# A change to a kernel

A Trainium2 kernel in raw Bass. Each change is traced through the code before it is run; then its result is given, and at the end why.

## The inputs

From the reference program:

~~~python
D_MODEL = 1024
BATCH = 1
SEQ = 256
DEPTH = 2
DEC_BATCH = 8
DEC_SEQ = 4
PAST_LEN = 1024
PAGE_SIZE = 128
HG_HEADS = 4
HG_DIM = 128
HG_WIDTH = HG_HEADS * HG_DIM
SSM_HEADS = 8
SSM_HEAD_DIM = 64
SSM_WIDTH = SSM_HEADS * SSM_HEAD_DIM
SSM_GROUPS = 2
SSM_STATE = 128
SSM_CONV = 4
SSM_CONV_DIM = SSM_WIDTH + 2 * SSM_GROUPS * SSM_STATE
ATT_WINDOWS = (128, 512, 2048)
ATT_DILATIONS = (1, 4, 16)
ATT_N_GROUPS = 3
ATT_HEADS = 4
ATT_HEAD_DIM = 64
ATT_WIDTH = ATT_HEADS * ATT_HEAD_DIM
ATT_KEYS = 128
ATT_BLOCK = 128
ATT_SCALE = ATT_HEAD_DIM ** -0.5
SCAN_CHUNK = 64
OFF_HG = 0
OFF_SSM = OFF_HG + 4 * HG_WIDTH
OFF_ATT = OFF_SSM + SSM_WIDTH + SSM_CONV_DIM + SSM_HEADS
OFF_GATE = OFF_ATT + ATT_N_GROUPS * 3 * ATT_WIDTH
N_IN = OFF_GATE + 3 * D_MODEL
D_FF = 11 * D_MODEL // 4
N_EXPERTS = 8
TOP_K = 2
D_FF_EXPERT = 7 * D_MODEL // 2
N_DENSE = (DEPTH + 1) // 2
N_MOE = DEPTH // 2
EPS = 1e-6
kernel_name = 'hybrid_hgrn2_ssd_dilated_decoder_step'
~~~

The reference program's inputs, by name, type and shape:

~~~text
x_prompt: float32 [1, 256, 1024]
x_sample: float32 [8, 4, 1024]
state_hgrn: float32 [2, 8, 4, 128, 128]
state_ssm: float32 [2, 8, 8, 64, 128]
state_conv: float32 [2, 8, 3, 1024]
cache_kv_w128: float32 [2, 8, 128, 2, 4, 64]
cache_kv_w512: float32 [2, 8, 512, 2, 4, 64]
cache_kv_w2048: float32 [2, 8, 1024, 2, 4, 64]
w_in: float32 [2, 1024, 8968]
mix_norm: float32 [2, 1024]
hgrn_lb_logits: float32 [2, 512]
hgrn_norm: float32 [2, 128]
ssm_conv_w: float32 [2, 4, 1024]
ssm_conv_b: float32 [2, 1024]
ssm_dt_bias: float32 [2, 8]
ssm_a_log: float32 [2, 8]
ssm_d: float32 [2, 8]
ssm_norm: float32 [2, 512]
att_q_norm: float32 [2, 3, 64]
att_k_norm: float32 [2, 3, 64]
w_out_hgrn: float32 [2, 512, 1024]
w_out_ssm: float32 [2, 512, 1024]
w_out_att: float32 [2, 256, 1024]
w_o: float32 [2, 1024, 1024]
ffn_norm: float32 [2, 1024]
w_ffn_up: float32 [1, 1024, 5632]
w_ffn_down: float32 [1, 2816, 1024]
w_router: float32 [1, 1024, 8]
w_moe_up: float32 [1, 8, 1024, 7168]
w_moe_down: float32 [1, 8, 3584, 1024]
~~~

## The kernel

This version passes the check below. Parts that the changes do not touch are left out, as marked.

~~~python
from contextlib import ExitStack
import concourse.bass as bass
from concourse import mybir
F32 = mybir.dt.float32
I32 = mybir.dt.int32
U32 = mybir.dt.uint32
ALU = mybir.AluOpType
ACT = mybir.ActivationFunctionType
AX = mybir.AxisListType
P = 128
D = 1024
KT = D // P
# ... lines 13 to 15 left out
DEPTH = 2
HH, SH, AH = 4, 8, 4
AG = 3
# ... lines 19 to 31 left out
N_IN = OFF_ATT + AG * 3 * 256 + 3 * D
BLK = [(0, 128), (128, 128), (256, 32)]
# ... lines 34 to 53 left out
NKEY = 128 + 4 * 128 + 4 * 64 + AG * TS
# ... lines 55 to 72 left out
def hybrid_decoder(nc, x_prompt, x_sample, state_hgrn, state_ssm, state_conv, cache_kv_w128, cache_kv_w512,
# ... lines 74 to 79 left out
    with ctx:
        def sb(name, shape, dt=F32):
            return ctx.enter_context(nc.sbuf_tensor(name, shape, dt))
        def sem(name):
            return ctx.enter_context(nc.semaphore(name))
# ... lines 85 to 89 left out
        xT = sb("xT", [P, KT, T])
# ... lines 91 to 94 left out
        def view(base, at, *shape):
            n = 1
            for s in shape:
                n *= s
            v = base[:, at:at + n]
            if len(shape) == 2:
                v = v.rearrange("p (a b) -> p a b", a=shape[0])
            elif len(shape) == 3:
                v = v.rearrange("p (a b c) -> p a b c", a=shape[0], b=shape[1])
# ... lines 104 to 156 left out
        kvtok = view(arena, 0, 3, AG, 512)
# ... lines 158 to 161 left out
        qxz = view(arena, 14592, AG, 4, P)
        kv_rows = view(small, 0, NKEY)
        qxs = view(small, NKEY, AG, 4, 32)
# ... lines 165 to 167 left out
        pTn = view(arena, 9216 + 9 * P, AG, P)
        om = [view(over, 2304 + 512 * i, 2, 256) for i in range(2)]
        assert 14592 + AG * 4 * P == 16128 and NKEY + AG * P <= 1400
# ... lines 171 to 177 left out
        xrow = [xT[:, :, :].rearrange("p k t -> p (k t)")[:, D * b:D * b + D] for b in range(2)]
# ... lines 179 to 204 left out
        rcount = arena[0:1, 10308:10312]
        wr = view(arena, 10768, KT, NEXP)
        rounds = arena[0:1, 10312:10313].bitcast(I32)
        rstd = arena[:, 10836:10836 + T]
        assert 10836 + T <= MOE0
        sc = [view(arena, 16128, 1, 384), view(arena, 16512, 2, 384)]
        PT = [view(arena, 17280, 1, 384), view(arena, 17664, 2, 384)]
        ident = sb("ident", [P, P])
        ones = sb("ones", [P, P])
        pairs = sb("pairs", [P, P])
        lmask = sb("lmask", [P, 7, P])
        causal = sb("causal", [P, P])
        scausal = sb("scausal", [TS, DB, DS])
        seqm = sb("seqm", [TS, DB])
        halfm = sb("halfm", [P, DB // 2])
        fourth = sb("fourth", [P, SH])
        own_row = sb("own_row", [P, 2, 4 * DS])
        amask = sb("amask", [P, 2, 3 * P])
        smask = sb("smask", [P, P])
        rmask = sb("rmask", [P, DS])
        nmask = sb("nmask", [P, AG * TS])
        hmask = sb("hmask", [P, 2 * AH])
        tmask = sb("tmask", [P, 2 * DS])
        reset = sb("reset", [P, T])
        iota = sb("iota", [P, P])
        steps = sb("steps", [P, 5 * T])
        dts = steps[0:SH, :].rearrange("p (i t) -> p i t", i=5)
        hg = [view(arena, 2688, TT, KT, 32), view(steps, 0, TT, KT, 32)]
        last_cols = [view(arena, 10368, T), view(arena, 10368 + T, T), view(steps, KT * CAP, T)]
        kb_far = [v[:, 5:7, :] for v in whole] + [view(steps, 0, 2, 256), view(over, 1280, 2, 256)]
        vecs = sb("vecs", [P, DEPTH, V_N])
        lb = sb("lb", [P, DEPTH, 2, 4])
        hv = sb("hv", [SH, DEPTH, 3])
        wdt = sb("wdt", [P, KT, SH])
        dskip = sb("dskip", [P, DEPTH, 4])
        ep = sb("ep", [P, 4, TS])
        col = sb("col", [P, 40])
        eps = sb("eps", [P, 1])
        lbe = sb("lbe", [P, DEPTH, 4])
        bank = [ctx.enter_context(nc.psum_tensor(f"bank{i}", [P, 512], F32)) for i in range(8)]
        signals = {name: sem(name) for name in PER | FFN_PER}
        raised = dict.fromkeys(PER | FFN_PER, 0)
        def at(name, L, k=1):
            return signals[name], L * PER[name] + k
        def at_norm(name, L, which, k=1):
            if which == 0:
                return at(name, L, k)
            return signals[FFN_NAME[name]], k
        def norm_signal(name, which):
            return FFN_NAME[name] if which else name
        FFN_NAME = dict(x_gained="f_gained", x_squared="f_squared", x_summed="f_summed", rstd_ready="f_rstd", h_ready="f_ready")
        def up(name):
            raised[name] += 1
            return signals[name], 1
        bank_filled = [sem(f"bank_filled{i}") for i in range(8)]
        bank_drained = [sem(f"bank_drained{i}") for i in range(8)]
        slab_in = [sem(f"slab_in{i}") for i in range(RING)]
        st_out = sem("st_out")
        ident_ready, consts_ready, vecs_in, x_in = map(sem, ("ident_ready", "consts_ready", "vecs_in", "x_in"))
        lb_ready, wdt_in, cstate_in, stored = map(sem, ("lb_ready", "wdt_in", "cstate_in", "stored"))
        s0_in = [sem(f"s0_in{i}") for i in range(2)]
        h0_in = [sem(f"h0_in{i}") for i in range(2)]
        conv_out, kv_out = [0] * DEPTH, [0] * DEPTH
        up_exp, a_ready, lb_exp = map(
            sem, ("up_exp", "a_ready", "lb_exp"))
        stores = [0]
        k_in = [sem(f"k_in{i}") for i in range(8)]
        k_used, om_used = sem("k_used"), sem("om_used")
        act_order, dve_order, pool_order = sem("act_order"), sem("dve_order"), sem("pool_order")
        jobs, fills = {}, [0] * 8
        def job(key, b):
            assert key not in jobs, key
            jobs[key] = (b, fills[b])
            fills[b] += 1
        acc_n = [0]
        def acc_job(key):
            job(key, 5 + acc_n[0] % 3)
            acc_n[0] += 1
        def level_banks(i):
            return (0, 1, 2) if i % 2 == 0 else (3, 4, 2)
        def level_end(L, i):
            return ("lvl", L, i, 0 if i == 7 else 2 if LEVELS[i] < DS else 1)
        def out_beside_scores(n):
            return [(0, n)] + [(1, n // 2)] * (n % 2)
        def plan_mixer(L):
            job(("norm", L, 0), 0)
            for t in range(N_PROJ):
                acc_job(("proj", L, t))
                if t == AT_VTOK:
                    for b in range(3):
                        job(("vtok", L, b), 1 + b)
                    job(("cstate", L), 4)
                if t == AT_DT:
                    acc_job(("dt", L))
                if t == AT_DT + 2:
                    acc_job(("dt_sum", L))
                i = (t - AT_LEVEL) // 2
                if t % 2 == AT_LEVEL % 2 and 0 <= i < 8:
                    b = level_banks(i)
                    job(("lvl", L, i, 0), b[0])
                    if i < 7:
                        job(("lvl", L, i, 1), b[1])
                    if LEVELS[i] < DS:
                        job(("lvl", L, i, 2), b[2])
                if t == AT_SAME:
                    for k in range(3):
                        job(("lvl", L, "same", k), (3, 4, 2)[k])
                if t == AT_KD:
                    for b in range(3):
                        job(("kdtok", L, b), b)
                if t == AT_CTAIL:
                    job(("ctail", L, 0), 4)
                    job(("ctail", L, 1), 0)
                if t == AT_HG_ST:
                    job(("hg_st", L), 3)
                if t in AT_HEAD:
                    h = AT_HEAD.index(t)
# ... lines 322 to 364 left out
            for g in range(AG):
# ... lines 366 to 393 left out
            for m in range(KT):
                acc_job(("wo", L, m))
                if L == DEPTH - 1 and m % 4 == 0:
                    for b in range(3):
                        job(("htok", b, m // 4), b)
                if L == DEPTH - 1 and m == 0:
# ... lines 400 to 408 left out
        for b in range(3):
            job(("xin", b, 0), 2 * b % 4)
            job(("xin", b, 1), 2 * b % 4 + 1)
        for L in range(DEPTH):
            job(("vecs", L), 4)
        for L in range(DEPTH):
            job(("dskip", L), 4)
        for L in range(DEPTH):
# ... lines 417 to 423 left out
        def filled(key):
            b, n = jobs[key]
            return bank_filled[b], n + 1
        def drained(key):
            b, n = jobs[key]
            return bank_drained[b], n + 1
        def psum(key):
            return bank[jobs[key][0]]
# ... lines 432 to 455 left out
        def plan_slabs(L):
# ... lines 457 to 460 left out
            for br, w in enumerate((w_out_hgrn, w_out_ssm)):
# ... lines 462 to 473 left out
        for L in range(DEPTH):
# ... lines 475 to 489 left out
        loop_signals = {name: sem(name) for name in LOOP}
        loop_raised = dict.fromkeys(LOOP, 0)
        (w_router_in, rounds_ready, dve_loop, top_apart, top_exp, chosen_ready, router_x, router_sq, token_rstd) = map(
            sem, ("w_router_in", "rounds_ready", "dve_loop", "top_apart", "top_exp", "chosen_ready", "router_x",
                  "router_sq", "token_rstd"))
        (x_seeded, tok_half0, tok_half1, slots_ready, x_scattered, x_here, y_out, y_added, out_stored,
         wait_passed) = map(
            sem, ("x_seeded", "tok_half0", "tok_half1", "slots_ready", "x_scattered", "x_here", "y_out", "y_added",
                  "out_stored", "wait_passed"))
        router_summed = sem("router_summed")
        tok_scaled, picked, gathered, first_here, row_turned, last_picked, last_turned, last_copied, last_rows = map(
            sem, ("tok_scaled", "picked", "gathered", "first_here", "row_turned", "last_picked", "last_turned",
                  "last_copied", "last_rows"))
        rows_back = sem("rows_back")
# ... lines 504 to 522 left out
        slab_here = [sem(f"slab_here{i}") for i in range(MRING)]
        done_after = {}
        for i, part in enumerate(eslabs):
# ... lines 526 to 535 left out
        def _(sp):
            issued = [0]
            def weights_until(n_end):
                for n in range(issued[0], n_end):
                    if n >= RING:
                        sp.wait_ge(*filled(last_use[n - RING]))
                    for c0, src in slabs[n]:
                        k, w = src.shape[1], src.shape[2]
# ... lines 544 to 563 left out
            for b, (t0, n) in enumerate(BLK):
                src = x_prompt[0, t0:t0 + n, :] if t0 < TP else x_sample.rearrange("b i d -> (b i) d")
                sp.dma_start(arena[0:n, b * D:(b + 1) * D], src).then_inc(x_in, 16)
            for L in range(DEPTH):
# ... lines 568 to 628 left out
                sp.wait_ge(*filled(("kvtok", L, AG - 1, 2)))
# ... lines 630 to 643 left out
                for g, dst in enumerate((p_kv128, p_kv512, p_kv2048)):
# ... lines 645 to 649 left out
                for g, dst in enumerate((s_kv128, s_kv512, s_kv2048)):
# ... lines 651 to 657 left out
            sp.wait_ge(*filled(("oT", DEPTH - 1)))
# ... lines 659 to 663 left out
            with sp.Fori(0, end) as r:
                for e in range(NEXP):
                    it = expert(r, e)
                    for n, (kind, k0, nk) in enumerate(eslabs):
# ... lines 668 to 680 left out
                for b, (t0, n) in enumerate(BLK):
# ... lines 682 to 685 left out
            sp.wait_ge(st_out, 16 * 2 * DEPTH)
            for i in range(2):
                sp.wait_ge(s0_in[i], 16 * 4 * DEPTH)
                sp.wait_ge(h0_in[i], 16 * 4 * DEPTH)
        @block.gpsimd
        def _(pool):
# ... lines 692 to 701 left out
            gp.affine_select(out=ident[:, :], in_=ident[:, :], compare_op=ALU.not_equal, fill=1.0, base=0,
                             pattern=[[-1, P]], channel_multiplier=1).then_inc(ident_ready, 1)
            pool.wait_ge(ident_ready, 1)
# ... lines 705 to 710 left out
            for i, h in enumerate(LEVELS[:7]):
# ... lines 712 to 750 left out
            gp.iota(cI, pattern=[[1, TS]], base=0, channel_multiplier=0).then_inc(consts_ready, 1)
            for L in range(DEPTH):
# ... lines 753 to 813 left out
            with pool.Fori(0, end) as r:
# ... lines 815 to 817 left out
                for b, (t0, n) in enumerate(BLK):
# ... lines 819 to 825 left out
                for b, (t0, n) in enumerate(BLK):
# ... lines 827 to 829 left out
        def _(pe):
# ... lines 831 to 844 left out
            def turn(out, in_):
                k, m = in_.shape
# ... lines 847 to 879 left out
            def proj_slab(L, keys, nk, src):
                w = take_slab(nk, P * len(keys))
                for i, key in enumerate(keys):
# ... lines 883 to 888 left out
            def token_rows(key, src, blk, tiles, fourfold=True):
                t0, n = BLK[blk]
                acc = open_bank(key)
                for i, m in enumerate(tiles):
# ... lines 893 to 1020 left out
            def dt_rows(L):
                acc = open_bank(("tokc", L))
                pe.wait_ge(*at("dt_ready", L))
                for b, (t0, n) in enumerate(BLK):
                    for i, r in enumerate((2, 0, 4)):
# ... lines 1026 to 1057 left out
            def ssd_y(L, j):
# ... lines 1059 to 1064 left out
                for i, (c0, c1, n, b, w0) in enumerate(parts):
# ... lines 1066 to 1178 left out
            def kv_rows_of(L):
                pe.wait_ge(*at("qk_ready", L, AG))
                for g in range(AG):
                    for b in range(3):
                        run(token_rows(("kvtok", L, g, b), att, b, [*heads_of(g, 2, 2), *heads_of(g, 4, 2)], False))
            def scores(L, n, k):
# ... lines 1185 to 1187 left out
                for g in range(AG):
# ... lines 1189 to 1191 left out
            def turn_weights(L, n, k):
# ... lines 1193 to 1195 left out
                for g in range(AG):
                    ins = turn(acc[:, P * g:P * g + P], sc[n % 2][:, k, P * g:P * g + P])
                close_bank(ins, ("pt", L, n, k))
            def weigh(L, n):
# ... lines 1200 to 1203 left out
                for k in range(tb + 1):
# ... lines 1205 to 1208 left out
                    for g in range(AG):
# ... lines 1210 to 1228 left out
            def sample_scores(L, pair):
# ... lines 1230 to 1251 left out
                if pair == 3:
                    for g in range(AG):
# ... lines 1254 to 1259 left out
            def sample_weights(L):
# ... lines 1261 to 1270 left out
                for g in range(AG):
# ... lines 1272 to 1278 left out
            def sample_new_values(L):
                oT = open_bank(("oT", L))
                pe.wait_ge(*drained(("pS", L, 1)))
                for p in range(2):
                    for g in range(AG):
# ... lines 1284 to 1324 left out
            def skip_columns():
                for L in range(DEPTH):
                    acc = open_bank(("dskip", L))
                    for j in range(4):
                        for e in range(2):
                            ins = put(acc[64 * e:64 * e + 64, j:j + 1], row_to(2 * j + e, 64), hv[:, L, 2:3])
                    close_bank(ins, ("dskip", L))
            def mixer(L):
                for t in range(N_PROJ):
                    run(proj_tile(L, t))
                    if t == 0:
                        pe.wait_ge(consts_ready, 1)
# ... lines 1337 to 1389 left out
                if L == DEPTH - 1:
# ... lines 1391 to 1393 left out
                for s in range(NS_WO):
                    w = take_slab(KT, 256)
                    for i in range(2):
# ... lines 1397 to 1403 left out
                        if L == DEPTH - 1 and s == 0 and i == 0:
                            pe.sem_inc(loop_signals["m_slab"], 2)
                        m = 2 * s + i
                        if L == DEPTH - 1 and m > 0:
                            router_tile(m - 1)
                    n_slab[0] += 1
                if L == DEPTH - 1:
                    router_tile(KT - 1)
            def router_tile(m):
                if m == 0:
                    pe.wait_ge(w_router_in, 16)
                    open_bank(("logits", 0))
                acc = psum(("logits", 0))
                pe.wait_ge(router_x, m + 1)
                for b, (t0, n) in enumerate(BLK):
                    ins = put(acc[0:n, 8 * b:8 * b + 8], hT[:, m, t0:t0 + n], wr[:, m, :], m == 0 and b == 0,
                              m == KT - 1 and b == 2)
                if m == KT - 1:
                    close_bank(ins, ("logits", 0))
                for b, (t0, n) in enumerate(BLK):
                    key = ("htok", b, m // 4)
                    rows = open_bank(key) if m % 4 == 0 else psum(key)
                    ins = turn(rows[0:n, P * (m % 4):P * (m % 4) + P], hT[:, m, t0:t0 + n])
                    if m % 4 == 3:
                        close_bank(ins, key)
            def dense(L):
                for s in range(NS_DUP):
                    w = take_slab(2 * KT, P)
                    for t in range(2):
                        key = ("up", L, s, t)
                        acc = open_bank(key)
                        src = xg if s == 0 else hT
                        for k in range(KT):
                            if s == 0 and t == 0:
                                pe.wait_ge(*at_norm("x_gained", L, 1, k + 1))
                            if s == 1 and t == 0:
                                pe.wait_ge(*at_norm("h_ready", L, 1, k + 1))
                            ins = put(acc[:, 0:T], w[:, KT * t + k, :], src[:, k, :], k == 0, k == KT - 1)
                        close_bank(ins, key)
                        if s == 0 and t == 0:
                            mean_over_features(L, 1)
                    n_slab[0] += 1
                h = NDT // 2
                for m in range(KT):
                    acc = open_bank(("down", L, m))
                    for half in range(2):
                        w = take_slab(h, P)
                        for k in range(h):
                            if m == 0:
                                pe.wait_ge(*drained(("up", L, half * h + k, 1)))
                            ins = put(acc[:, 0:T], w[:, k, :], ff[:, half * h + k, :],
                                      half == 0 and k == 0, half == 1 and k == h - 1)
                        n_slab[0] += 1
                    close_bank(ins, ("down", L, m))
            pe.wait_ge(ident_ready, 1)
            pe.wait_ge(x_in, 48)
            for b, (t0, n) in enumerate(BLK):
                for k in range(2):
                    acc = open_bank(("xin", b, k))
                    for i in range(4):
                        m = 4 * k + i
                        ins = turn(acc[:, P * i:P * i + n], arena[0:n, b * D + P * m:b * D + P * m + P])
                    close_bank(ins, ("xin", b, k))
            pe.wait_ge(vecs_in, 16 * 14 * DEPTH)
            for L in range(DEPTH):
                acc = open_bank(("vecs", L))
                ins = turn(acc[:, 0:V_N], arena[0:V_N, 3 * D + P * L:3 * D + P * L + P])
                close_bank(ins, ("vecs", L))
            for L in range(DEPTH):
                mixer(L)
                if L == 0:
                    dense(L)
            def turn_rows(b):
                t0, n = BLK[b]
                for k in range(2):
                    acc = open_bank(("xrow", b, k))
                    for i in range(4):
                        ins = turn(acc[0:n, P * i:P * i + P], xT[:, 4 * k + i, t0:t0 + n])
                    close_bank(ins, ("xrow", b, k))
            sums = open_bank(("sums", 0))
            pe.wait_ge(router_summed, KT - 1)
            for b, (t0, n) in enumerate(BLK):
                ins = put(sums[0:n, b:b + 1], xsq[:, 0, t0:t0 + n], ones[:, 0:1], b == 0, b == 2)
            close_bank(ins, ("sums", 0))
            pe.wait_ge(*drained(("wo", 1, KT - 1)))
            pe.sem_inc(loop_signals["m_slab"], LOOP["m_slab"] - 18)
            turn_rows(0)
            turn_rows(1)
            acc = open_bank(("rank", 0))
            pe.wait_ge(chosen_ready, 1)
            for b, (t0, n) in enumerate(BLK):
                for c in range(b + 1):
                    rows = P if c < b else n
                    to = ones[0:P, 0:n] if c < b else causal[0:n, 0:n]
                    put(acc[0:n, 8 * b:8 * b + 8], to, chosen[0:rows, c, :], b == 0, False)
            for b, (t0, n) in enumerate(BLK):
                ins = put(acc[0:1, 32:32 + NEXP], ones[0:n, 0:1], chosen[0:n, b, :], False, b == 2)
            close_bank(ins, ("rank", 0))
            turn_rows(2)
            pe.wait_ge(*drained(("htok", 2, 1)))
            pe.wait_ge(*drained(("rank", 0)))
            gate_bank, up_bank, y_bank = (0, 1, 2), (3, 4, 5), (6, 7)
            first_bank = (2, 4)
            end = pe.alloc_register("pe_rounds")
            with pe.Fori(0, end) as r:
                pe.wait_ge(tok_half0, 3)
                pe.wait_ge(tok_half1, 3)
                pe.wait_ge(picked, 3 * r + 3)
                for k in range(KT):
                    for b, (t0, n) in enumerate(BLK):
                        for q in range(4):
                            ins = put(bank[first_bank[k // 4]][32 * q:32 * q + 32, CAP * (k % 4):CAP * (k % 4) + CAP],
                                      htokv[0:n, b, q, 32 * k:32 * k + 32], first_pick[0:n, b, :], b == 0, b == 2)
                    if k % 4 == 3:
                        ins.then_inc(gathered, 1)
                for b in range(3):
                    for k in range(2):
                        pe.wait_ge(*drained(("xrow", b, k)))
                for e in range(NEXP):
                    it = expert(r, e)
                    def turn_last(b):
                        for tb, (t0, nt) in enumerate(BLK):
# ... lines 1526 to 1586 left out
                for tb, (t0, nt) in enumerate(BLK):
# ... lines 1588 to 1599 left out
        def _(act):
# ... lines 1601 to 1611 left out
            def empty(ins, key):
                ins.then_inc(bank_drained[jobs[key][0]], 1)
                act.wait_ge(*drained(key))
            def fn(out, in_, f, **kw):
                return nc.scalar.activation(out, in_, f, **kw)
            def copy_out(out, key, src):
                act.wait_ge(*filled(key))
                empty(fn(out, src, ACT.Copy), key)
            def halve_out(out, key, src):
                act.wait_ge(*filled(key))
                empty(fn(out, src, ACT.Copy, scale=0.5), key)
            def features_mean(L, which):
                for m in range(KT):
# ... lines 1625 to 1628 left out
                    say_norm(fn(hT[:, m, :], xT[:, m, :], ACT.Square), "x_squared", L, which, m + 1)
                act.wait_ge(consts_ready, 1)
# ... lines 1631 to 1669 left out
            def conv_tails(L):
                for k in range(2):
                    key = ("ctail", L, k)
                    act.wait_ge(*filled(key))
                    step(fn(crows[0:3, 512 * k:512 * k + 512], psum(key)[0:3, :], ACT.Copy))
                    empty(fn(crows[32:56, 512 * k:512 * k + 512], psum(key)[32:56, :], ACT.Copy), key)
# ... lines 1676 to 1683 left out
            def dt_rows(L):
                key = ("tokc", L)
                act.wait_ge(*filled(key))
                empty(fn(tokc.rearrange("p a b c -> p (a b c)"), psum(key)[:, 0:72], ACT.Copy), key)
# ... lines 1688 to 1719 left out
            def attention(L):
                act.wait_ge(*at("ssm_done", L))
                for g in range(AG):
                    for b, (t0, n) in enumerate(BLK):
# ... lines 1724 to 1758 left out
                step(fn(pT0, psum(key)[:, 0:P], ACT.Copy))
                empty(fn(pTn[0:TS].rearrange("p a r -> p (a r)"), psum(key)[0:TS, P:512], ACT.Copy), key)
                key = ("pS", L, 2)
                copy_out(pT2.rearrange("p a r -> p (a r)"), key, psum(key)[:, 0:2 * P])
            def first_factors():
                for L in range(DEPTH):
                    key = ("dskip", L)
                    copy_out(dskip[:, L, :], key, psum(key)[:, 0:4])
                for L in range(DEPTH):
                    ins = fn(hv[:, L, 1:2], hv[:, L, 1:2], ACT.Exp)
# ... lines 1769 to 1774 left out
            def mixer(L):
# ... lines 1776 to 1780 left out
                for t in range(N_PROJ):
# ... lines 1782 to 1798 left out
                    elif t < 28:
                        act.wait_ge(*filled(key))
                        step(fn(xpad[:, t - 20, TAIL:PADW], psum(key)[:, 0:TP], ACT.Copy))
                        v = xpad[:, t - 20, PADW:PADT].rearrange("p (b c) -> p b c", b=DB)[:, :, TAIL:TAIL + DS]
                        empty(fn(v, tail4(psum(key)[:, TP:T]), ACT.Copy), key)
# ... lines 1804 to 1835 left out
                        decayed_keys(L)
                        dt_log(L)
                    if t == AT_CTAIL:
                        conv_tails(L)
                    if t == AT_HG_ST:
                        hgrn_prompt_state(L)
                        dt_exp(L)
                        act.wait_ge(*at("conv_done", L))
                        say(fn(cve[:, :, 0:CW], cv[:, :, 0:CW], ACT.Tanh), "conv_exp", L)
                    if t == AT_TOKC:
                        dt_rows(L)
                    if t == AT_HG_MEAN - 1:
                        hgrn_squares(L)
                    if t == AT_HG_MEAN:
                        hgrn_rstd(L)
                    if t in AT_QK:
                        qk_rstd(L, AT_QK.index(t))
                    if t + 1 in AT_QK:
                        qk_squares(L, AT_QK.index(t + 1))
                    if t == AT_BTOK:
                        ssd_b_rows(L)
                    if t == AT_SSM_ST:
                        copy_out(ssm_st, ("ssm_st", L), psum(("ssm_st", L))[:, :])
                    if t in AT_STATE:
                        j = AT_STATE.index(t)
                        for k in range(2):
                            hkey = ("h0T", L, j, k)
                            copy_out(h0T[j % 2][:, 4 * k:4 * k + 4, :].rearrange("n b p -> n (b p)"), hkey,
                                     psum(hkey)[:, :])
                    if t == AT_SSM_MEAN - 1:
                        ssd_squares(L)
                    if t == AT_SSM_MEAN:
                        ssd_rstd(L)
                attention(L)
            def dense(L):
                features_mean(L, 1)
                for s in range(NS_DUP):
                    key = ("up", L, s, 0)
                    e = ffe[s % 4]
                    if s >= 3:
                        act.wait_ge(*drained(("up", L, max(s - 4, 0), 1)))
                    if s == 0:
                        act.wait_ge(*drained(("up", L, 0, 0)))
                        fn(ffe[3], e, ACT.Tanh, scale=0.5).then_inc(up_exp, 1)
                        continue
                    act.wait_ge(*filled(key))
                    fn(e, psum(key)[:, 0:T], ACT.Tanh, scale=0.5).then_inc(up_exp, 1)
            for L in range(DEPTH):
                vr = arena[:, 3 * D + P * L:3 * D + P * L + P]
                rows = [(V_MIX, mix_norm[L].rearrange("(a p) -> a p", p=P)),
                        (V_FFN, ffn_norm[L].rearrange("(a p) -> a p", p=P)),
                        (V_CW, ssm_conv_w[L].rearrange("j (a p) -> (j a) p", p=P)),
                        (V_CB, ssm_conv_b[L].rearrange("(a p) -> a p", p=P)),
                        (V_SN, ssm_norm[L].rearrange("(a p) -> a p", p=P)),
                        (V_HN, hgrn_norm[L:L + 1, :]),
                        (V_LB, hgrn_lb_logits[L].rearrange("(a p) -> a p", p=P))]
                for r, src in rows:
                    act.dma_start(vr[r:r + src.shape[0], :], src).then_inc(vecs_in, 16)
                for r, src in ((V_QN, att_q_norm[L]), (V_KN, att_k_norm[L])):
                    for e in range(2):
# ... lines 1896 to 1907 stand in the diff
                step(fn(vecs[:, L, 0:V_CW], psum(key)[:, 0:V_CW], ACT.Copy))
                step(fn(vecs[:, L, V_CW:V_SN], psum(key)[:, V_CW:V_SN], ACT.Copy, scale=0.5))
                empty(fn(vecs[:, L, V_SN:V_N], psum(key)[:, V_SN:V_N], ACT.Copy), key)
            for L in range(DEPTH):
                mixer(L)
                if L == 0:
                    dense(L)
            def token_copies(half):
                for b, (t0, n) in enumerate(BLK):
                    key = ("htok", b, half)
                    act.wait_ge(*filled(key))
                    out = htokv[0:n, b, :, P * half:P * half + P].rearrange("t g (k f) -> t k g f", k=4)
                    src = psum(key)[0:n, :].rearrange("t (k g f) -> t k g f", k=4, g=4)
                    ins = fn(out, src, ACT.Copy)
                    ins.then_inc((tok_half0, tok_half1)[half], 1)
                    act.wait_ge((tok_half0, tok_half1)[half], b + 1)
                    act.sem_inc(bank_drained[jobs[key][0]], 1)
            for m in range(KT):
                act.wait_ge(*drained(("wo", 1, m)))
                ins = fn(xsq[:, m, :], xT[:, m, :], ACT.Square)
                ins.then_inc(router_sq, 1)
                act.wait_ge(router_sq, m + 1)
                if m == 5:
                    token_copies(0)
            step(fn(t_ln[:, 0:1], eps[:, :], ACT.Ln))
            key = ("sums", 0)
            act.wait_ge(*filled(key))
            step(fn(t_ln[:, 0:2], psum(key)[:, 0:2], ACT.Ln, scale=1.0 / D, bias=eps[:, :]))
            empty(fn(t_ln[0:TS, 2:3], psum(key)[0:TS, 2:3], ACT.Ln, scale=1.0 / D, bias=eps[0:TS, :]), key)
            ins = fn(t_rstd, t_ln, ACT.Exp, scale=-0.5)
            ins.then_inc(token_rstd, 1)
            token_copies(1)
            act.wait_ge(token_rstd, 1)
            act.wait_ge(top_apart, 1)
            ins = fn(rw[:, 0, :], rw[:, 0, :], ACT.Exp)
            ins.then_inc(top_exp, 1)
            act.wait_ge(top_exp, 1)
            act.wait_ge(*filled(("xrow", 2, 1)))
            for b, (t0, n) in enumerate(BLK):
                for k in range(2):
                    key = ("xrow", b, k)
                    copy_out(xrow[b][0:n, 512 * k:512 * k + 512], key, psum(key)[0:n, :])
            advance(act, "m_exp", "m_y")
            end = act.alloc_register("act_rounds")
            def load_rows(e):
                for q, src in enumerate(slots_of(xslots, e)):
                    act.dma_start(hraw[32 * q:32 * q + 32, :].rearrange("p (b c) -> p b c", b=TT), src).then_inc(x_here, 16)
            def store_rows(e):
                for q, dst in enumerate(slots_of(yslots, e)):
                    act.dma_start(dst, yb[32 * q:32 * q + 32, :, :]).then_inc(y_out, 16)
            with act.Fori(0, end) as r:
                for i in range(2):
                    act.wait_ge(gathered, 2 * r + i + 1)
                    fn(hg[0][:, :, 4 * i:4 * i + 4, :].rearrange("p f k t -> p k f t"),
                       bank[(2, 4)[i]][:, 0:4 * CAP].rearrange("p (k f t) -> p k f t", k=4, f=TT), ACT.Copy
                       ).then_inc(first_here, 1)
                for b, (t0, n) in enumerate(BLK):
                    fn(htok[0:n, b, :], htok[0:n, b, :], ACT.Copy, scale=pick_scale[0:n, b:b + 1]).then_inc(tok_scaled, 1)
                act.wait_ge(tok_scaled, 3 * r + 3)
                act.sem_inc(wait_passed, 1)
                act.wait_ge(x_scattered, 96 * (r + 1))
                load_rows(1)
                for e in range(NEXP):
# ... lines 1971 to 1981 left out
                    if e == NEXP - 1:
                        for b in range(TT):
                            act.wait_ge(last_turned, 3 * r + b + 1)
                            fn(last_cols[b], bank[6 + b % 2][:, 0:T], ACT.Copy).then_inc(last_copied, 1)
# ... lines 1986 to 1990 left out
                    fn(yf[:, 0:512], bank[6][:, :], ACT.Copy).then_inc(*lup("m_y"))
                    fn(yf[:, 512:768], bank[7][:, 0:256], ACT.Copy).then_inc(*lup("m_y"))
# ... lines 1993 to 1997 left out
        def _(dve):
# ... lines 1999 to 2007 left out
            def empty(ins, key):
                ins.then_inc(bank_drained[jobs[key][0]], 1)
                dve.wait_ge(*drained(key))
# ... lines 2011 to 2018 left out
            def gain(L, which, m):
                v = (V_FFN if which else V_MIX) + m
                ins = ve.tensor_scalar(xg[:, m, :], xT[:, m, :], vecs[:, L, v:v + 1], None, ALU.mult)
# ... lines 2022 to 2031 left out
            def normalise(L, which):
                dve.wait_ge(*at_norm("rstd_ready", L, which))
                v = V_MIX if which == 0 else V_FFN
                for m in range(KT):
                    ins = ve.scalar_tensor_tensor(hT[:, m, :], xT[:, m, :], vecs[:, L, v + m:v + m + 1], rstd,
# ... lines 2037 to 2077 left out
            def level_mask(L, i):
# ... lines 2079 to 2084 left out
                for b, a in enumerate((a00, a11, aS)):
# ... lines 2086 to 2175 left out
            def dt_start(L):
                dve.wait_ge(*drained(("dt_sum", L)))
                step(ve.tensor_scalar(u, yall[0:SH, 9, :], hv[:, L, 0:1], None, ALU.add))
                say(ve.scalar_tensor_tensor(dt_tmp, u, -1.0, u, ALU.mult, ALU.min), "dt_neg", L)
            def dt_sums(L):
# ... lines 2181 to 2183 left out
                step(ve.tensor_scalar(cum, u, hv[:, L, 1:2], -1.0, ALU.mult, ALU.mult))
# ... lines 2185 to 2259 left out
            def sample_queries(L):
                step(ve.memset(qxs, 0.0))
                step(ve.memset(qxz, 0.0))
                for p in range(2):
                    for e in range(2):
                        r = slice(64 * e, 64 * e + 64)
                        for g in range(AG):
# ... lines 2267 to 2300 left out
            def sample_rows(L):
# ... lines 2302 to 2315 left out
                empty(masked(896, near, 384, AG * TS, nmask[:, :], False), near)
# ... lines 2317 to 2340 left out
            def mixer(L):
# ... lines 2342 to 2406 left out
                if L == DEPTH - 1:
# ... lines 2408 to 2412 left out
                for m in range(KT):
                    key = ("wo", L, m)
                    dve.wait_ge(*filled(key))
                    empty(halved(xT[:, m, :], psum(key)[:, 0:T], xT[:, m, :], ALU.add), key)
# ... lines 2417 to 2422 left out
                    if L == DEPTH - 1:
                        g = V_FFN + m
                        ins = ve.tensor_scalar(hT[:, m, :], xT[:, m, :], vecs[:, L, g:g + 1], None, ALU.mult)
# ... lines 2426 to 2431 left out
            def dense(L):
# ... lines 2433 to 2453 left out
                for m in range(KT):
                    key = ("down", L, m)
                    dve.wait_ge(*filled(key))
                    empty(tt(xT[:, m, :], xT[:, m, :], psum(key)[:, 0:T], ALU.add), key)
# ... lines 2458 to 2461 left out
            def lower_bounds():
                dve.wait_ge(lb_exp, 1)
                step(tt(s4, lbe[:, 0, :], lbe[:, 1, :], ALU.add))
                step(ve.reciprocal(s4, s4))
                for L in range(DEPTH):
                    step(tt(lbe[:, L, :], lbe[:, L, :], s4, ALU.mult))
                step(tt(s4, lbe[:, 0, :], lbe[:, 1, :], ALU.add))
                step(tt(lb[:, 0, 0, :], lbe[:, 0, :], lbe[:, 0, :], ALU.subtract))
                step(tt(lb[:, 1, 0, :], s4, lbe[:, 0, :], ALU.subtract))
                step(ve.tensor_scalar(lb[:, :, 1, :], lb[:, :, 0, :], -1.0, 1.0, ALU.mult, ALU.add))
            def attention_masks():
                dve.wait_ge(consts_ready, 1)
                dI = yall[:, 0:2, 0:P].bitcast(I32)
                tI = yall[:, 4:6, 0:P].bitcast(I32)
                tF = yall[:, 6:8, 0:P]
                nearF = yall[:, 2, 4:4 + P]
                for g, dil in enumerate((1, 4, 16)):
                    out = amask[:, :, P * g:P * g + P]
                    step(ve.tensor_scalar(tI, dI, dil - 1, None, ALU.bitwise_and))
                    step(ve.tensor_copy(tF, tI))
                    step(ve.tensor_scalar(tF, tF, 0.0, None, ALU.is_equal))
                    step(ve.tensor_copy(out, dI))
                    if g == 0:
                        step(ve.tensor_scalar(nearF, out[:, 1, :], 128.0, None, ALU.is_le))
                    step(ve.tensor_scalar(out, out, 0.0, None, ALU.is_ge))
                    step(tt(out, out, tF, ALU.mult))
                    if g == 0:
                        step(tt(out[:, 1, :], out[:, 1, :], nearF, ALU.mult))
                    step(ve.tensor_scalar(out, out, 1.0, -NEG, ALU.subtract, ALU.mult))
                pI, cI = yall[:, 2, 0:2].bitcast(I32), yall[:, 3, 0:TS].bitcast(I32)
                qI = yall[:, 3, 32:64].bitcast(I32)
                rI = yall[:, 2, 140:146].bitcast(I32)
                rF = yall[:, 2, 146:152]
                tok_p, seq_p, pair_p, head_p, half_p = (rF[:, i:i + 1] for i in range(5))
                tok_c, seq_c = yall[:, 3, 64:96], yall[:, 3, 96:128]
                step(ve.tensor_scalar(rI[:, 0:1], pI[:, 0:1], 3, None, ALU.bitwise_and))
                step(ve.tensor_scalar(rI[:, 1:2], pI[:, 0:1], 6, None, ALU.logical_shift_right))
                for i, shift, low in ((2, 3, 3), (3, 2, 7), (4, 4, 1)):
                    step(ve.tensor_scalar(rI[:, i:i + 1], pI[:, 0:1], shift, None, ALU.logical_shift_right))
                    step(ve.tensor_scalar(rI[:, i:i + 1], rI[:, i:i + 1], low, None, ALU.bitwise_and))
                step(ve.tensor_copy(rF[:, 0:5], rI[:, 0:5]))
                step(ve.scalar_tensor_tensor(seq_p, pair_p, 2.0, seq_p, ALU.mult, ALU.add))
                step(ve.tensor_scalar(qI, cI, 3, None, ALU.bitwise_and))
                step(ve.tensor_copy(tok_c, qI))
                step(ve.tensor_scalar(cI, cI, 2, None, ALU.logical_shift_right))
                step(ve.tensor_copy(seq_c, cI))
                step(ve.tensor_scalar(smask[:, :], iota[:, :], tok_p, None, ALU.is_ge))
                step(ve.tensor_scalar(rmask[:, :], iota[:, 0:DS], tok_p, None, ALU.is_equal))
                step(ve.tensor_scalar(hmask[:, :], iota[:, 0:2 * AH], head_p, None, ALU.is_equal))
                step(ve.scalar_tensor_tensor(half_p, half_p, float(DS), tok_p, ALU.mult, ALU.add))
                step(ve.tensor_scalar(tmask[:, :], iota[:, 0:2 * DS], half_p, None, ALU.is_equal))
                step(ve.tensor_scalar(seq_c, seq_c, seq_p, None, ALU.is_equal))
                for g in range(AG):
                    o = nmask[:, TS * g:TS * g + TS]
                    step(ve.tensor_scalar(o, tok_c, tok_p, None, ALU.is_le if g == 0 else ALU.is_equal))
# ... lines 2517 to 2525 stand in the diff
                add_square(0, 0, m)
            dve.wait_ge(*drained(("vecs", 1)))
            l0, l1 = (vecs[:, L, V_LB:V_LB + 4] for L in range(DEPTH))
            m4, s4 = col[:, 0:4], col[:, 4:8]
            step(tt(m4, l0, l1, ALU.max))
            step(tt(lbe[:, 0, :], l0, m4, ALU.subtract))
            ins = tt(lbe[:, 1, :], l1, m4, ALU.subtract)
            ins.then_inc(lb_ready, 1)
            dve.wait_ge(lb_ready, 1)
            for L in range(DEPTH):
                mixer(L)
                if L == 0:
                    dense(L)
            dve.wait_ge(stored, 16 * kv_out[1])
            key = ("logits", 0)
            dve.wait_ge(*filled(key))
            step(ve.tensor_copy(lg[:, 0:2, :].rearrange("p b e -> p (b e)"), psum(key)[:, 0:16]))
            empty(ve.tensor_copy(lg[0:TS, 2, :], psum(key)[0:TS, 16:24]), key)
            for b, (t0, n) in enumerate(BLK):
                step(ve.max(top[0:n, b, :], lg[0:n, b, :]))
                step(ve.max_index(topi[0:n, b, :], top[0:n, b, :], lg[0:n, b, :]))
            step(ve.tensor_copy(topf.rearrange("p b e -> p (b e)"), topi.rearrange("p b e -> p (b e)")))
            step(tt(pick, iota[:, 0:NEXP].unsqueeze(1).unsqueeze(1).to_broadcast([P, 3, 2, NEXP]),
                    topf[:, :, 0:2].unsqueeze(3).to_broadcast([P, 3, 2, NEXP]), ALU.is_equal))
            ins = tt(chosen, pick[:, :, 0, :], pick[:, :, 1, :], ALU.add)
            ins.then_inc(chosen_ready, 1)
            dve.wait_ge(chosen_ready, 1)
            step(tt(order2[:, :, 0], topf[:, :, 0], topf[:, :, 1], ALU.min))
            step(tt(order2[:, :, 1], topf[:, :, 0], topf[:, :, 1], ALU.max))
            step(tt(pick, iota[:, 0:NEXP].unsqueeze(1).unsqueeze(1).to_broadcast([P, 3, 2, NEXP]),
                    order2.unsqueeze(3).to_broadcast([P, 3, 2, NEXP]), ALU.is_equal))
            step(ve.tensor_scalar(first_slot, order2, float(CAP), OFF_END - 1, ALU.mult, ALU.add))
            step(ve.tensor_scalar(lo_0, order2[:, :, 0], 0.0, None, ALU.is_equal))
            step(ve.tensor_scalar(hi_7, order2[:, :, 1], float(NEXP - 1), OFF_END, ALU.is_equal, ALU.mult))
            e1, den, p1, p2 = (rw[:, i, :] for i in range(4))
            step(tt(e1, top[:, :, 1], top[:, :, 0], ALU.subtract))
            dve.wait_ge(token_rstd, 1)
            ins = tt(e1, e1, t_rstd, ALU.mult)
            ins.then_inc(top_apart, 1)
            dve.wait_ge(top_apart, 1)
            step(ve.tensor_copy(pick_scale, t_rstd))
            def to_slots(step, done):
                step(ve.tensor_scalar(near, rank2, 1.0, None, ALU.is_ge))
                step(ve.scalar_tensor_tensor(near, rank2, float(CAP), near, ALU.is_le, ALU.mult))
                step(tt(place, rank2, first_slot, ALU.add))
                step(ve.scalar_tensor_tensor(slot_row, near, -OFF_END, place, ALU.mult, ALU.add))
                step(tt(hi_at, place[:, :, 1], hi_7, ALU.add))
                step(ve.scalar_tensor_tensor(rank_7, rank2[:, :, 1], 1.0 / OFF_END, hi_7, ALU.mult, ALU.mult))
                ins = ve.scalar_tensor_tensor(slot_early, near[:, :, 1], -OFF_END, hi_at, ALU.mult, ALU.add)
                ins.then_inc(slots_ready, 1)
                dve.wait_ge(slots_ready, done)
            def pick_first(step):
                step(tt(rank_0, rank2[:, :, 0], lo_0, ALU.mult))
                for b, (t0, n) in enumerate(BLK):
# ... lines 2580 to 2612 left out
            def add_expert(b, rows, weight):
                n = BLK[b][1]
                ve.scalar_tensor_tensor(xrow[b][0:n, :], rows[b][0:n, :], weight, xrow[b][0:n, :],
                                        ALU.mult, ALU.add).then_inc(y_added, 1)
            with dve.Fori(0, end) as r:
# ... lines 2618 to 2627 left out
                for e in range(NEXP):
# ... lines 2629 to 2649 left out
                    else:
                        for b, (t0, n) in enumerate(BLK):
# ... lines 2652 to 2661 left out
                for b in range(3):
                    add_expert(b, ylo, masked[0:BLK[b][1], b, 0:1])
                for b in range(3):
                    dve.wait_ge(y_added, 18 * r + b + 1)
                    add_expert(b, yhi, early2[0:BLK[b][1], b:b + 1])
                dve.wait_ge(y_added, 18 * r + 6)
                for b, (t0, n) in enumerate(BLK):
# ... lines 2669 to 2680 left out
        assert raised == {k: DEPTH * v for k, v in PER.items()} | FFN_PER, raised
# ... lines 2682 to 2690 left out
def kernel(**inputs):
# ... lines 2692 to 2697 left out
    for name in _INS:
        a = _np.ascontiguousarray(inputs[name])
        arrays[f"in_{name}_dram"] = a
        args.append(nc.dram_tensor(f"in_{name}_dram", a.shape, _mybir.dt.from_np(a.dtype), kind="ExternalInput").ap())
    for i, shape in enumerate(_OUTS):
        args.append(nc.dram_tensor(f"out_{i}_dram", shape, _mybir.dt.float32, kind="ExternalOutput").ap())
# ... lines 2704 to 2706 left out
~~~

## The check

Each version is built for the chip and then run in the instruction-level simulator with its race detector on. The run must end, and the outputs must be finite and agree with the reference within bounds. A version can fail by a data race, a semaphore race, a deadlock, NaN or inf, wrong values, a read of memory that it has not written, or a refusal by the build. The simulator fills memory that was never written with NaN and refuses most reads of bytes that still belong to an earlier tile.

## Change 1, to the kernel above

~~~diff
--- before.py
+++ after.py
@@ -1896,12 +1896,6 @@
                         act.dma_start(vr[r:r + AG, 64 * e:64 * e + 64], src).then_inc(vecs_in, 16)
                 for k, src in enumerate((ssm_dt_bias, ssm_a_log, ssm_d)):
                     act.dma_start(hv[:, L, k:k + 1], src[L].rearrange("(h a) -> h a", a=1)).then_inc(vecs_in, 16)
-            for b, (t0, n) in enumerate(BLK):
-                for k in range(2):
-                    key = ("xin", b, k)
-                    act.wait_ge(*filled(key))
-                    empty(fn(xT[:, 4 * k:4 * k + 4, t0:t0 + n],
-                             psum(key)[:, :].rearrange("p (m t) -> p m t", m=4)[:, :, 0:n], ACT.Copy), key)
             for L in range(DEPTH):
                 key = ("vecs", L)
                 act.wait_ge(*filled(key))
@@ -2517,9 +2511,13 @@
                     step(tt(o, o, seq_c, ALU.mult))
                 for v in (smask, rmask, nmask):
                     step(ve.tensor_scalar(v[:, :], v[:, :], 1.0, -NEG, ALU.subtract, ALU.mult))
+            for b, (t0, n) in enumerate(BLK):
+                for k in range(2):
+                    key = ("xin", b, k)
+                    dve.wait_ge(*filled(key))
+                    empty(ve.tensor_copy(xT[:, 4 * k:4 * k + 4, t0:t0 + n],
+                                         psum(key)[:, :].rearrange("p (m t) -> p m t", m=4)[:, :, 0:n]), key)
             dve.wait_ge(*drained(("vecs", 0)))
-            for b in range(3):
-                dve.wait_ge(*drained(("xin", b, 1)))
             for m in range(KT):
                 gain(0, 0, m)
             for m in range(1, KT):
~~~

### Trace

1. Hunk one removes six ACT copies: each waits on `filled(("xin", b, k))`, copies PSUM to `xT[:, 4k:4k+4, t0:t0+n]`, raises `bank_drained`, then makes ACT wait on `drained`. Hunk two adds the same copies to DVE as `ve.tensor_copy`, after the mask loop and before `drained(("vecs", 0))`, and deletes the three DVE waits on `drained(("xin", b, 1))`. Touched: `xT`, banks 0 to 3 and their two semaphore families.

2. Banks and counts. `job(("xin", b, 0), 2 * b % 4)` gives b=0 banks 0 and 1, b=1 banks 2 and 3, b=2 banks 0 and 1 again. Each of the six keys still has one drain: banks 0 and 1 reach 2, banks 2 and 3 reach 1. Key (0,0) asks for filled 1 on bank 0, key (1,1) for 1 on bank 3, key (2,1) for 2 on bank 1. DVE's `empty` raises the same semaphore and then waits on it itself, so totals do not move.

3. Is the new operand legal? The output is fp32 SBUF [128, 4, n], the input is one fp32 PSUM tensor viewed as 4 by 128 and cut to n. For b=2, n=32, so only columns 128m to 128m+31 are read, the ones that `acc[:, P * i:P * i + n]` writes. The Trainium skill's PSUM page allows VectorE one PSUM input. Legal, and only written bytes are read.

4. Could DVE now close a cycle? It reaches the copies after `attention_masks`, which waits on `consts_ready` from the pool. PE needs the drains of b=0 before it refills banks 0 and 1 for b=2. PE's printed waits before that are `ident_ready` and `x_in`. The pool's printed wait is also `ident_ready`, though part of its constant code is left out. No cycle shows; PE merely stalls until the masks are finished. DVE's following `vecs` wait needs PE to finish b=2 and ACT to drain bank 4; DVE has finished its copies by then.

5. DVE's own readers: `gain(0, 0, m)` reads `xT[:, m, :]`. The deleted waits ordered it after ACT. Now each `empty` ends in `dve.wait_ge(*drained(key))`, so all six writes have completed before the first gain. That same-engine read-after-write has its semaphore and closes.

6. Who else reads `xT` early? ACT does: `features_mean` runs `fn(hT[:, m, :], xT[:, m, :], ACT.Square)` for m=0 to 7. Before the change, ACT's own six drained waits preceded this. They have all gone, and hunk one puts nothing in their place. What orders ACT's first square after DVE's last copy?

7. ACT's printed path to that point: DMA issue; then `act.wait_ge(*filled(key))` for `("vecs", L)`; three copies each; then its mixer. The vecs jobs lie in bank 4, which DVE does not drain for xin. PE fills vecs after issuing the b=2 transposes, and those wait for DVE's drains of b=0. So through vecs ACT learns that keys (0,0) and (0,1) were drained. Bank 2 and 3 keys and both b=2 keys carry no such guarantee: vecs filled says that PE wrote those xin banks, not that DVE emptied them.

8. Could a later ACT wait supply it? `first_factors` waits on dskip, also bank 4, with PE as producer; its position is not printed. The printed `consts_ready` wait in `features_mean` comes after the squares and comes from the pool. Lines 1625 to 1628, just before the square, and 1776 to 1780 are left out, so an unseen wait on, say, `x_gained` would close it. The printed router loop uses `drained(("wo", 1, m))` before its square, a wait on the producer of the residual. For layer 0's first norm the former producer was ACT itself, whose in-loop waits were enough.

9. Tracing m=0 at layer 0: ACT reads columns 0 to 287 of `xT[:, 0, :]`. DVE writes columns 128 to 255 under key (1,0) and 256 to 287 under key (2,0). Queues of two engines carry no mutual order; the overview page of the Trainium skill says that engines synchronise only through semaphores. With m=7 the same holds through keys (1,1) and (2,1).

10. Forecast: bank reuse, counts and DVE's reads hold. The weak point is ACT's layer 0 square of `xT`, which lost its ordering on the printed lines. An unordered cross-engine read and write of the same SBUF bytes is a data race. The left-out lines keep a pass possible.

Verdict before the run: it fails with a data race (chance of passing: 23 in 100).

### Result

The version failed with a data race.

~~~text
RaceCondition: Single-core race (core 0)
READ(xT) without proper synchronization with prior op WRITE(xT) which is DVE instruction #3, but this READ is only synchronized with DVE instructions through #2.
Prior Instruction I-15535 : DVE TensorCopy wait:S[bank_filled2]>=1 out=[dt.float32@xT_set+128:[[2304, 128], [288, 4], [1, 128]]] in=[dt.float32@bank2_set:[[512, 128], [1, 512]]]  update:S[bank_drained2]++1
Current Instruction I-13557 : ACT Activation wait:S[bank_drained4]>=2 out=[dt.float32@hflat_set:[[2304, 128], [1, 288]]] in=[dt.float32@xT_set:[[2304, 128], [1, 288]], 0, 1, 0] func=ActivationFunctionType.Square  update:S[x_squared]++1
~~~

## Trying a fix

Steps 6 to 9 found it: I-13557, ACT's `Square` over `xT`, waits only on `bank_drained4` and races I-15535, DVE's key (1,0) copy from `bank2`. ACT needs a wait on `drained(("xin", 2, 1))` before `mixer`; DVE's last copy follows its own waits on the other five.

~~~diff
--- before.py
+++ after.py
@@ -1903,4 +1903,5 @@
                 step(fn(vecs[:, L, V_CW:V_SN], psum(key)[:, V_CW:V_SN], ACT.Copy, scale=0.5))
                 empty(fn(vecs[:, L, V_SN:V_N], psum(key)[:, V_SN:V_N], ACT.Copy), key)
+            act.wait_ge(*drained(("xin", 2, 1)))
             for L in range(DEPTH):
                 mixer(L)
~~~

The wait asks for 2 on `bank_drained1`, DVE's sixth increment, and so covers all six writes before any square. Later increments of that semaphore follow the counted ones through PE's bank reuse. DVE's copies need PE and the masks but no ACT result on the printed lines, so no cycle shows. No count changes. Left-out pool or DVE lines could still hold a dependency on ACT, or a second race hidden by the first; both seem unlikely. Chance of passing: 90 in 100.

The patched version passed the check.

The run confirms that ordering ACT after DVE's last copy is enough; the patched version was not run on a chip. The patch cures the fault and keeps the copies on DVE. Squares m=0 to 3 now also wait for the k=1 copies; waits per half in `features_mean` would avoid that only for key (2,1), since DVE's copy of key (2,0) follows those of (0,1) and (1,1). The forecast's "DVE's copies need PE and the masks" is false: the message counts key (1,0) as DVE #3, so no mask instruction came first.

## Why change 1 failed

The rule, from the message and the Trainium skill's overview: engines synchronise only through semaphores, so a reader on another engine needs a wait that covers every write it reads. Before the change ACT's own waits on `drained(key)`, issued inside `empty`, protected the squares. A chip is exposed to the same unordered read and could square stale columns; not run.

The trace in hindsight. Steps 6, 7 and 9 decided it and hold. Step 7's account that only keys (0,0) and (0,1) were ordered agrees with DVE being seen through #2. Step 10's data race was reported.

Step 8 rested on left-out lines and kept a pass open; the result settles that they hold no sufficient wait before the Square. Step 4's finding of no cycle is borne out by the patched version, which keeps the DVE copies and passes. Step 4 is false in "It reaches the copies after `attention_masks`" and in "PE merely stalls until the masks are finished": the mask loop ends the body of `def attention_masks():`, no call to it stands between that body and the copies, and the message counts the copy of key (1,0) as DVE instruction #3, so the masks had not run before it.

To carry over. When a copy out of PSUM moves to another engine, list the old engine's later reads of the destination: its completion waits leave with the copy, and waits on a different bank may cover only some of the writes.
